# A change to a kernel

A Trainium2 kernel in raw Bass. Each change is traced through the code before it is run; then its result is given, and at the end why.

## The inputs

From the reference program:

~~~python
D_MODEL = 1024
BATCH = 1
SEQ = 512
DEPTH = 2
N_A = DEPTH // 2
N_B = DEPTH - N_A
N_HEADS = 16
HEAD_DIM = D_MODEL // N_HEADS
D_FF = 4 * D_MODEL
CONV_W = 3
Q_BLOCK = 128
N_MOD = 6
EPS = 1e-6
kernel_name = "yoco_shortconv_fox_adaln_trunk"
_drawn_inputs = setup_inputs
def setup_inputs(seed: int = 0) -> dict:
    key = jax.random.key(seed)
    ks = jax.random.split(key, 24)
    D, H, hd, FF = D_MODEL, N_HEADS, HEAD_DIM, D_FF
    nrm = lambda k, shape, s: jax.random.normal(k, shape, jnp.float32) * s
    gain = lambda k, shape: 1.0 + 0.05 * jax.random.normal(k, shape, jnp.float32)
    return {
        "x": nrm(ks[0], (BATCH, SEQ, D), 1.0),
        "c": nrm(ks[1], (BATCH, D), 1.0),
        "ada_w": nrm(ks[2], (DEPTH, D, N_MOD * D), 0.5 * D ** -0.5),
        "ada_b": nrm(ks[3], (DEPTH, N_MOD * D), 0.1),
        "norm_mix_g": gain(ks[4], (DEPTH, D)),
        "norm_mlp_g": gain(ks[5], (DEPTH, D)),
        "sc_w_in": nrm(ks[6], (N_A, D, 3 * D), D ** -0.5),
        "sc_conv": nrm(ks[7], (N_A, CONV_W, D), CONV_W ** -0.5),
        "sc_w_out": nrm(ks[8], (N_A, D, D), D ** -0.5),
        "kv_norm_g": gain(ks[9], (D,)),
        "w_kv": nrm(ks[10], (D, 2 * D), D ** -0.5),
        "k_norm_g": gain(ks[11], (hd,)),
        "w_f": nrm(ks[12], (D, H), 0.5 * D ** -0.5),
        "b_f": jax.random.uniform(ks[13], (H,), jnp.float32, 1.0, 6.0),
        "q_w": nrm(ks[14], (N_B, D, D), D ** -0.5),
        "q_norm_g": gain(ks[15], (N_B, hd)),
        "o_w": nrm(ks[16], (N_B, D, D), D ** -0.5),
        "mlp_w1": nrm(ks[17], (DEPTH, D, FF), D ** -0.5),
        "mlp_w2": nrm(ks[18], (DEPTH, FF, D), FF ** -0.5),
    }
def setup_inputs(seed=0):
    import zlib
    import numpy as np
    out = dict(_drawn_inputs(seed))
    spreads = {}
    factors = {'kv_norm_g': 8.0, 'k_norm_g': 8.0, 'w_f': 8.0, 'q_norm_g': 8.0}
    for name, (base, spread) in spreads.items():
        noise = np.random.default_rng([zlib.crc32(name.encode()), seed]).standard_normal(out[name].shape)
        drawn = base * np.exp(spread * noise) if base else spread * noise
        out[name] = __import__('jax').numpy.asarray(drawn.astype(out[name].dtype))
    for name, factor in factors.items():
        out[name] = (out[name] * factor).astype(out[name].dtype)
    return out
~~~

## The kernel

This version passes the check below. Parts that the changes do not touch are left out, as marked.

~~~python
from contextlib import ExitStack
import concourse.bass as bass
from concourse import mybir
F32 = mybir.dt.float32
F32R = mybir.dt.float32r
BF16 = mybir.dt.bfloat16
ALU = mybir.AluOpType
ACT = mybir.ActivationFunctionType
AX_X = mybir.AxisListType.X
P = 128
D = 1024
T = 512
KT = D // P
TT = T // P
FF = 4 * D
CH = FF // D
HEADS = 16
# ... lines 18 to 22 left out
WIN = 0
WOUT = WIN + 3 * KT
MLP0 = WOUT + KT
KVQ = MLP0 + 2 * CH * KT
OUT = KVQ + 3 * KT
MLP1 = OUT + KT
BLOCKS = MLP1 + 2 * CH * KT
GROUP = 4
# ... lines 31 to 34 left out
KVQ_BANK = {"q": 0, "k": 1, "v": 2}
MISC = 3
R_C, R_MIX, R_MLP, R_CONV, R_KV, R_KN, R_QN = 0, 8, 24, 40, 64, 72, 73
ROWS = 74
# ... lines 39 to 44 left out
def yoco_trunk(nc, x_in, c_in, ada_w, ada_b, norm_mix_g, norm_mlp_g, sc_w_in, sc_conv, sc_w_out,
# ... lines 46 to 71 left out
    h_hi, h_lo = stacked(region_h, [("h_hi", act3, F32R), ("h_lo", act3, F32R)])
    region_g = region(2 * size(act3, F32))
    g_hi, g_lo = stacked(region_g, [("g_hi", act3, F32R), ("g_lo", act3, F32R)])
# ... lines 75 to 85 left out
    o_hi, o_lo = stacked(region_o, [("o_hi", act3, F32R), ("o_lo", act3, F32R)])
# ... lines 87 to 91 left out
    wf_hi, wf_lo, wf_raw, fg_u, fg_l, fg_a, fg_b, fg_p = stacked(region_o, [
# ... lines 93 to 97 left out
    w_hi = new("w_hi", [P, 2, KT, P], F32R)
    w_lo = new("w_lo", [P, 2, KT, P], F32R)
    rms = new("rms", [P, T], F32)
    ssum = new("ssum", [P, T], F32)
    ta = new("ta", [P, 2, T], F32)
    tb = new("tb", [P, 2, T], F32)
    tc = new("tc", [P, 2, T], F32)
    ty = new("ty", [P, 2, T], F32)
    tv = new("tv", [P, T], F32)
    ident = new("ident", [P, P], F32)
    ones = new("ones", [P, P], F32)
# ... lines 109 to 115 left out
    cols = new("cols", [P, ROWS], F32)
    ada_bias = new("ada_bias", [P, 2 * NMOD * KT], F32)
    mod = new("mod", [P, 2 * NMOD * KT], F32)
    gains = new("gains", [P, 4, KT], F32)
# ... lines 120 to 122 left out
    eps_col = new("eps_col", [P, 1], F32)
# ... lines 124 to 128 left out
    def mcol(layer, part, j):
        k = (layer * NMOD + part) * KT
        return mod[:, k + j:k + j + 1] if isinstance(j, int) else mod[:, bass.ds(j + k, 1)]
# ... lines 132 to 135 left out
    with ExitStack() as ctx:
        bank = [ctx.enter_context(nc.psum_tensor(f"bank{i}", [P, T], F32)) for i in range(8)]
        def sem(name):
            return ctx.enter_context(nc.semaphore(name))
        rows_in = sem("rows_in")
        x_loaded = sem("x_loaded")
        wf_loaded = sem("wf_loaded")
# ... lines 143 to 156 left out
        ada_pool = sem("ada_pool")
        ada_turned = sem("ada_turned")
        ada_red = sem("ada_red")
        mod_ok = sem("mod_ok")
# ... lines 161 to 166 stand in the diff
        norm_v = sem("norm_v")
        norm_ok = sem("norm_ok")
        xn_ok = sem("xn_ok")
        hf_ok = sem("hf_ok")
        hh_ok = sem("hh_ok")
        h_ok = sem("h_ok")
        hi_ok = sem("hi_ok")
        lo_ok = sem("lo_ok")
        pe_done = sem("pe_done")
        bank_free = sem("bank_free")
# ... lines 177 to 182 left out
        g_ok = sem("g_ok")
# ... lines 184 to 194 left out
        wf_hi_ok = sem("wf_hi_ok")
        wf_ok = sem("wf_ok")
        wf_zero = sem("wf_zero")
        fg_pe = sem("fg_pe")
# ... lines 199 to 211 left out
        o_hi_ok = sem("o_hi_ok")
        o_ok = sem("o_ok")
        y_turned = sem("y_turned")
        y_ok = sem("y_ok")
# ... lines 216 to 222 stand in the diff
        C_IDENT, C_EPS, C_ONES, C_IDENT_B, C_MASK, C_HEAD, C_PICK, C_NEG_F = 1, 2, 3, 4, 5, 7, 8, 9
        @block.sync
        def _(sp):
            def rows(first, src):
# ... lines 227 to 259 left out
            def mlp(layer, first):
                w1 = mlp_w1[layer].rearrange("(k p) n -> p k n", p=P)
                w2 = mlp_w2[layer].rearrange("(k p) n -> p k n", p=P)
                with sp.Fori(0, CH) as c:
                    pairs(KT * c + first // 2, KT // 2,
                          lambda i: w1[:, :, bass.ds(c * D + i * (2 * P), 2 * P)])
                    pairs(KT * c + (first + KT) // 2, KT // 2,
                          lambda i: w2[:, bass.ds(c * KT, KT), bass.ds(i * (2 * P), 2 * P)])
# ... lines 268 to 274 left out
            for (kind, j), b in BLOCK_OF.items():
                half, slot = b % 2, b // 2 % 2
# ... lines 277 to 291 left out
        def _(pool):
            steps = [0]
            def link(ins):
                steps[0] += 1
                ins.then_inc(pool_step, 1)
                pool.wait_ge(pool_step, steps[0])
# ... lines 298 to 313 left out
            def load(i):
                layer, k, c0, n = todo[i]
# ... lines 316 to 321 left out
            after(pool.affine_select(out=mask_b[:], in_=mask_b[:], compare_op=ALU.is_ge, fill=MASKED,
                                     base=0, pattern=[[-1, P]], channel_multiplier=1), consts)
# ... lines 324 to 328 left out
            for part in range(3):
                one = pool.affine_select(out=pick[:], in_=pick[:], compare_op=ALU.not_equal, fill=1.0,
                                         base=-32 * part, pattern=[[-1, HEADS], [0, P]],
# ... lines 332 to 365 left out
            half = T // 2
# ... lines 367 to 369 left out
            src, dst, shift = fg_a, fg_b, 1
            while shift < T:
                add = pool.tensor_tensor(dst[:, half:], src[:, half:],
                                         src[:, half - shift:half + T - shift], ALU.add)
                link(add)
                src, dst, shift = dst, src, 2 * shift
            f = src[:, half:]
            link(pool.tensor_copy(neg_f[0:HEADS, :], f))
            link(pool.tensor_tensor(fg_u[:], f, neg_f[0:HEADS, :], ALU.subtract))
            link(pool.tensor_copy(neg_f[32:32 + HEADS, :], fg_u[:]))
            link(pool.tensor_copy(fg_p[:], fg_u[:]))
            pool.tensor_tensor(neg_f[64:64 + HEADS, :], fg_u[:], fg_p[:], ALU.subtract).then_inc(fg_ok, 1)
# ... lines 382 to 395 stand in the diff
                    pe.wait_ge(bank_free, 4 * g + jj - 3)
                b, s, out = 4 * g + jj, jj % 2, bank[jj]
                if between:
                    part_of(b, s, out, hi, lo, range(0, 4), ready)
                    between()
                    last = part_of(b, s, out, hi, lo, range(4, KT), ready)
                else:
                    last = part_of(b, s, out, hi, lo, range(KT), ready)
                last.then_inc(pe_done, 1)
            def layer(first, n, hi, lo, ready):
# ... lines 406 to 414 stand in the diff
                        pe.wait_ge(ada_red, n - 3)
                    for i in range(4):
                        c = (ADA_ORDER[n] % ADA_L1) * 4 + i
                        t = turn(bank[4 + n % 4][:, i * P:(i + 1) * P], ada_acc[:, c * P:(c + 1) * P], ident[:])
                    t.then_inc(ada_turned, 1)
# ... lines 420 to 425 left out
            for j in range(KT):
                if j >= 4:
                    pe.wait_ge(x_ok, j - 3)
# ... lines 429 to 435 stand in the diff
            ada_turn(0, ADA_HALF)
            pe.wait_ge(x_ok, KT)
            first_h = lambda k: pe.wait_ge(h_ok, H_MIX0 + k + 1)
            for jj in range(2):
                part_of(jj, jj, bank[jj], h_hi, h_lo, range(0, KT // 2), first_h if jj == 0 else None)
            pe.wait_ge(ada_used, 2 * KT)
            ada_turn(ADA_HALF, ADA_GATE)
            for jj in range(2):
                part_of(jj, jj, bank[jj], h_hi, h_lo, range(KT // 2, KT), first_h if jj == 0 else None).then_inc(pe_done, 1)
            for jj in range(2, GROUP):
                dense(0, jj, h_hi, h_lo)
            layer(1, 3 * KT // GROUP - 1, h_hi, h_lo, None)
            pe.wait_ge(ada_pool, KT)
            ada_turn(ADA_GATE, ADA_MLP)
            for jj in range(GROUP):
# ... lines 451 to 483 stand in the diff
                    if j >= 2:
                        pe.wait_ge(y_ok, j - 1)
                    for t in range(TT):
# ... lines 487 to 500 stand in the diff
                hi, lo = (g_hi, g_lo) if kind == "q" else (h_hi, h_lo)
                last = part_of(b, b % 2, bank[KVQ_BANK[kind]], hi, lo, tiles, ready)
                if tiles[-1] == KT - 1:
                    last.then_inc(pe_done, 1)
# ... lines 505 to 513 left out
            def logits(h):
                hi, lo = q_pad[h % 2]
# ... lines 516 to 540 left out
            def output(h):
# ... lines 542 to 548 left out
                def add(v, kt, t, first=False, end=False):
# ... lines 550 to 552 left out
                for kt in range(1, TT):
                    add(v_hi, kt, pt_hi)
                    add(v_hi, kt, pt_lo)
                    add(v_lo, kt, pt_hi)
                add(v_hi, 0, pt_lo)
# ... lines 558 to 573 stand in the diff
            kvq("q", 0, EARLY, lambda k: pe.wait_ge(h_ok, H_Q + k + 1))
            pe.wait_ge(hn_v, 1)
            v_turn(0)
            kvq("q", 0, LATE, lambda k: pe.wait_ge(h_ok, H_Q + k + 1))
# ... lines 578 to 581 left out
            for i in range(KT):
# ... lines 583 to 605 left out
                if nxt < KT:
                    kvq("v", nxt, range(0, 3))
                turn_probs(2 * i + 1)
                if nxt < KT:
                    kvq("v", nxt, range(3, KT))
# ... lines 611 to 619 stand in the diff
        def _(act):
            steps = [0]
            go = nc.scalar.activation
            def link(ins):
                steps[0] += 1
                ins.then_inc(act_step, 1)
                act.wait_ge(act_step, steps[0])
            def split(g, jj):
                g, jj = g + jj // GROUP, jj % GROUP
                s, pair = jj % 2, jj // 2
                if isinstance(g, int) and 4 * g + jj in BLOCK_OF.values() and s:
                    act.wait_ge(half_in[pair], 16 * (g - KVQ // 4) + 16)
                else:
                    act.wait_ge(raw_in[pair], 16 * g + 16)
                if not isinstance(g, int) or 4 * g + jj >= 2:
                    act.wait_ge(pe_done, 4 * g + jj - 1)
                go(w_hi[:, s, :, :], raw[:, pair, :, s * P:(s + 1) * P], ACT.Copy).then_inc(hi_ok, 1)
            def groups(first, n, step, written_out=False):
                if written_out:
                    for j in range(n * GROUP):
                        step(first + j // GROUP, j % GROUP, j)
                    return
                with act.Fori(0, n) as i:
                    for jj in range(GROUP):
                        step(i + first, jj, 4 * i + jj)
            def square_tile(m, j, s):
# ... lines 646 to 663 stand in the diff
            for j in range(KT):
                act.wait_ge(x_turned, j + 1)
                go(x[:, j, :], bank[j % 4][:], ACT.Copy).then_inc(x_ok, 1)
# ... lines 667 to 673 stand in the diff
                if j % (KT // 2) == 0:
                    act.wait_ge(mod_ok, M_HALF if j == 0 else M_MIX0)
                h_tile(H_MIX0 + j, j, h_hi, gains[:, 0, j:j + 1], mcol(0, 0, j))
            def step_cg(g, jj, j):
                split(g, jj + 2)
                act.wait_ge(pe_done, 4 * g + jj + 1)
                go(z[:, bass.ds(j, 1), CONV - 1:] if not isinstance(j, int) else z[:, j:j + 1, CONV - 1:],
                   bank[jj][:].rearrange("p (a t) -> p a t", a=1), ACT.Copy).then_inc(bank_free, 1)
            def step_xv(g, jj, j):
                split(g, jj + 2)
            def step_bg(g, jj, j):
                act.wait_ge(bank_free, 4 * g + jj - 1)
                z_t = z[:, bass.ds(j, 1), CONV - 1:] if not isinstance(j, int) else z[:, j:j + 1, CONV - 1:]
                go(ta[:, jj % 2, :].rearrange("p (a t) -> p a t", a=1), z_t, ACT.Copy,
                   scale=col(cols, j + (R_CONV + 2 * KT))).then_inc(conv0, 1)
                split(g, jj + 2)
                act.wait_ge(bank_free, 4 * g + jj + 1)
                go(tile3(g_hi, j), tb[:, jj % 2, :], ACT.Copy).then_inc(g_hi_ok, 1)
# ... lines 692 to 710 stand in the diff
                        act.wait_ge(pe_done, 4 * g + jj + 1)
                        act.wait_ge(bank_free, 4 * g + jj)
                        act.wait_ge(g_ok, KT * c + j + (g_base - 1))
                        go(ta[:, jj % 2, :], bank[jj][:], ACT.Relu).then_inc(bank_free, 1)
                        act.wait_ge(bank_free, 4 * g + jj + 1)
                        go(tile3(g_hi, j), ta[:, jj % 2, :], ACT.Square).then_inc(g_hi_ok, 1)
                    return step
                def step_down(g, jj, j):
                    split(g, jj + 2)
                def step_final(g, jj, j):
                    if j < KT - 2:
                        split(g, jj + 2)
                    if j:
                        y_tile(j - 1)
                def y_tile(j):
                    act.wait_ge(y_turned, j + 1)
                    go(y_rows[:, j, :, :], bank[4 + j % 2][:].rearrange("p (t f) -> p t f", f=P),
                       ACT.Copy).then_inc(y_ok, 1)
                g0 = first // GROUP
                with act.Fori(0, CH - 1) as c:
                    groups(4 * c + g0, 2, step_up(c))
                    groups(4 * c + (g0 + 2), 2, step_down)
                c = CH - 1
                groups(4 * c + g0, 2, step_up(c))
                act.wait_ge(g_ok, g_base + KT * CH)
                if final:
# ... lines 737 to 750 stand in the diff
            link(go(fg_l[:], fg_l[:], ACT.Exp, scale=-1.0))
            go(fg_l[:], fg_l[:], ACT.Ln, bias=ones[0:HEADS, 0:1]).then_inc(fg_act, 1)
            def after_block(kind, j):
                b = BLOCK_OF[kind, j] + 2
                split(b // GROUP, b % GROUP)
            def head_square(kind, j):
                act.wait_ge(pe_done, BLOCK_OF[kind, j] + 1)
# ... lines 758 to 788 left out
            def q_high(h):
                half = h % 2
# ... lines 791 to 795 left out
            def exponentials(h):
                for i, qt in enumerate(Q_TILES):
# ... lines 798 to 804 left out
                    go(probs[:, P_OFF[qt]:P_OFF[qt] + n], bank[at_bank][:, c0:c0 + n], ACT.Exp,
                       bias=neg_max[:, s:s + 1], accum_out=p_sum[:, s:s + 1]).then_inc(exp_ok, 1)
            def probs_high(h):
                for i in range(3):
# ... lines 809 to 812 left out
                    go(pt_hi[:, first:first + n, :],
                       bank[4 + i][:, 0:n * P].rearrange("p (b c) -> p b c", c=P),
                       ACT.Copy).then_inc(pt_hi_ok, 1)
            def out_high(h):
# ... lines 817 to 823 stand in the diff
                    h_tile(H_Q + j, j, g_hi, gains[:, 2, j:j + 1], mcol(1, 0, j))
            query_input(0, KT // 2)
            head_square("k", 0)
# ... lines 827 to 838 left out
            for i in range(KT):
# ... lines 840 to 858 left out
                if nxt < KT:
                    k_high(nxt)
                    after_block("k", nxt)
# ... lines 862 to 872 stand in the diff
            tt, stt, ts = nc.vector.tensor_tensor, nc.vector.scalar_tensor_tensor, nc.vector.tensor_scalar
            def link(ins):
                steps[0] += 1
                ins.then_inc(vec_step, 1)
                dve.wait_ge(vec_step, steps[0])
            def split(g, jj):
                g, jj = g + jj // GROUP, jj % GROUP
                s, pair = jj % 2, jj // 2
                dve.wait_ge(hi_ok, 4 * g + jj + 1)
                tt(w_lo[:, s, :, :], raw[:, pair, :, s * P:(s + 1) * P], w_hi[:, s, :, :],
                   ALU.subtract).then_inc(lo_ok, 1)
            def groups(first, n, step, written_out=False, j0=0):
                if written_out:
                    for j in range(n * GROUP):
                        step(first + j // GROUP, j % GROUP, j0 + j)
                    return
                with dve.Fori(0, n) as i:
                    for jj in range(GROUP):
                        step(i + first, jj, 4 * i + jj)
            def add_square(m, s):
                dve.wait_ge(sq_ok, m + 1)
                if not isinstance(m, int) or m:
                    dve.wait_ge(ss_ok, m)
                tt(ssum[:], ssum[:], tb[:, s, :], ALU.add).then_inc(ss_ok, 1)
            def refine_start(dst, y):
                link(stt(out=dst, in0=y, scalar=-0.5, in1=y, op0=ALU.mult, op1=ALU.mult))
# ... lines 899 to 916 stand in the diff
                for j in range(first, last):
# ... lines 918 to 923 stand in the diff
                    dve.wait_ge(ada_turned, n + 1)
                    nc.vector.tensor_reduce(mod[:, 4 * g:4 * g + 4], bank[4 + n % 4][:].rearrange("p (a b) -> p a b", b=P),
                                            AX_X, ALU.add).then_inc(ada_red, 1)
                dve.wait_ge(ada_red, last)
                for n in range(first, last):
                    part = slice(4 * ADA_ORDER[n], 4 * ADA_ORDER[n] + 4)
                    done = tt(mod[:, part], mod[:, part], ada_bias[:, part], ALU.add)
                link(done)
            def gain(n, layer, part, row, tiles=(0, KT)):
                k = (layer * NMOD + part) * KT
                return stt(out=gains[:, n, tiles[0]:tiles[1]], in0=mod[:, k + tiles[0]:k + tiles[1]], scalar=1.0,
                           in1=cols[:, row + tiles[0]:row + tiles[1]], op0=ALU.add, op1=ALU.mult)
# ... lines 936 to 947 left out
            nc.vector.tensor_copy(cols[:], bank[7][:, 0:ROWS]).then_inc(cols_ok, 1)
# ... lines 949 to 954 left out
            tt(c_act[:], cols[:, R_C:R_C + KT], c_tmp[:], ALU.mult).then_inc(c_ok, 1)
            link(ts(q_gain[:], cols[:, R_QN:R_QN + 1], HD ** -0.5, None, ALU.mult))
            link(nc.vector.memset(ssum[:], 0.0))
            dve.wait_ge(c_ok, 1)
# ... lines 959 to 965 stand in the diff
            gain(0, 0, 1, R_MIX, (0, KT // 2)).then_inc(mod_ok, 1)
            split(0, 0)
            make_h(H_MIX0, h_hi, h_lo, 0, KT // 2)
            split(0, 1)
# ... lines 970 to 972 left out
            gain(0, 0, 1, R_MIX, (KT // 2, KT)).then_inc(mod_ok, 1)
# ... lines 974 to 1001 left out
            def step_proj(layer, part, base):
                def step(g, jj, j):
                    split(g, jj + 2)
                    dve.wait_ge(pe_done, 4 * g + jj + 1)
                    dve.wait_ge(bank_free, 4 * g + jj)
                    stt(out=tile3(x, j), in0=bank[jj][:], scalar=mcol(layer, part, j), in1=tile3(x, j),
                        op0=ALU.mult, op1=ALU.add).then_inc(bank_free, 1)
                    if base:
                        add_square(j + base, jj % 2)
# ... lines 1011 to 1024 stand in the diff
                        split(g, jj + 2)
                        dve.wait_ge(bank_free, 4 * g + jj + 1)
                        tt(tb[:, s, :], ta[:, s, :], ta[:, s, :], ALU.mult).then_inc(g_a, 1)
                        dve.wait_ge(g_a, KT * c + j + (g_base - KT + 1))
                        dve.wait_ge(g_hi_ok, KT * c + j + (g_base + 1))
                        tt(tile3(g_lo, j), tb[:, s, :], tile3(g_hi, j), ALU.subtract).then_inc(g_ok, 1)
                    return step
                def step_final(g, jj, j):
                    if j < KT - 2:
                        split(g, jj + 2)
                    dve.wait_ge(pe_done, 4 * g + jj + 1)
                    dve.wait_ge(bank_free, 4 * g + jj)
                    stt(out=x[:, j, :], in0=bank[jj][:], scalar=mcol(layer, 5, j), in1=x[:, j, :],
                        op0=ALU.mult, op1=ALU.add).then_inc(bank_free, 1)
                g0 = first // GROUP
# ... lines 1040 to 1043 left out
                if final:
                    groups(4 * c + g0, 2, step_up(c))
                    groups(4 * c + g0 + 2, 2, step_final, True)
                    return
                ada_reduce(ADA_L1, ADA_L1 + 4)
# ... lines 1049 to 1063 stand in the diff
            def root_of(kind):
                return (tc[:, 0, :], ty[:, 0, :]) if kind == "q" else (tv[:], ty[:, 1, :])
            def head_norm(kind, j):
                v, y = root_of(kind)
# ... lines 1068 to 1083 left out
            def q_low(h):
                own = slice((h % 2) * HD, (h % 2 + 1) * HD)
                hi, lo = q_pad[h % 2]
# ... lines 1087 to 1147 left out
                    after_block("k", nxt)
                    q_low(2 * nxt + 1)
            out_low(HEADS - 1)
            dve.wait_ge(normed, 2 * KT)
# ... lines 1152 to 1161 stand in the diff
    import numpy as np
    import concourse.bacc as bacc
    from concourse.bass_utils import run_bass_kernel_spmd
    nc = bacc.Bacc("TRN2", target_bir_lowering=False, num_devices=1)
# ... lines 1166 to 1174 left out
~~~

## The check

Each version is built for the chip and then run in the instruction-level simulator with its race detector on. The run must end, and the outputs must be finite and agree with the reference within bounds. A version can fail by a data race, a semaphore race, a deadlock, NaN or inf, wrong values, a read of memory that it has not written, or a refusal by the build. The simulator fills memory that was never written with NaN and refuses most reads of bytes that still belong to an earlier tile.

## Change 1, to the kernel above

~~~diff
--- before.py
+++ after.py
@@ -161,6 +161,9 @@
         x_turned = sem("x_turned")
         x_ok = sem("x_ok")
         sq_ok = sem("sq_ok")
+        half_done = sem("half_done")
+        half_ok = sem("half_ok")
+        sq_half = sem("sq_half")
         ss_ok = sem("ss_ok")
         norm_pe = sem("norm_pe")
         norm_y = sem("norm_y")
@@ -216,7 +219,12 @@
         block = ctx.enter_context(nc.Block())
         G_CONV, G_MLP0 = 0, KT
         G_MLP1 = KT + CH * KT
-        H_MIX0, H_MLP0, H_KV, H_Q, H_MLP1 = 0, 8, 16, 24, 32
+        H_MIX0, H_MLP0, H_KV, H_Q, H_MLP1 = 0, KT, 3 * KT, 5 * KT, 6 * KT
+        HALF = [slice(0, T // 2), slice(T // 2, T)]
+        ALL = slice(0, T)
+        SQ = [0, KT, 2 * KT - 1, 3 * KT - 2]
+        def norm_no(n, half):
+            return 2 * n - 1 + half if n else 0
         ADA_ORDER = [0, 2, 1, 3] + list(range(4, 2 * NMOD * KT // 4))
         ADA_HALF, ADA_GATE, ADA_MLP, ADA_GATE2, ADA_L1, ADA_ALL = 2, 4, 6, 10, 12, 24
         M_HALF, M_MIX0, M_MLP0, M_MIX1 = 1, 2, 3, 4
@@ -382,14 +390,16 @@
         @block.tensor
         def _(pe):
             mm, turn = nc.tensor.matmul, nc.tensor.transpose
-            def part_of(b, s, out, hi, lo, tiles, ready=None):
+            def products(out, weights_hi, weights_lo, hi, lo, k, cols=ALL):
+                mm(out[:, cols], weights_hi, hi[:, k, cols], start=(k == 0), stop=False)
+                mm(out[:, cols], weights_hi, lo[:, k, cols], start=False, stop=False)
+                return mm(out[:, cols], weights_lo, hi[:, k, cols], start=False, stop=(k == KT - 1))
+            def part_of(b, s, out, hi, lo, tiles, ready=None, cols=ALL):
                 pe.wait_ge(lo_ok, b + 1)
                 for k in tiles:
                     if ready:
                         ready(k)
-                    mm(out[:], w_hi[:, s, k, :], hi[:, k, :], start=(k == 0), stop=False)
-                    mm(out[:], w_hi[:, s, k, :], lo[:, k, :], start=False, stop=False)
-                    last = mm(out[:], w_lo[:, s, k, :], hi[:, k, :], start=False, stop=(k == KT - 1))
+                    last = products(out, w_hi[:, s, k, :], w_lo[:, s, k, :], hi, lo, k, cols)
                 return last
             def dense(g, jj, hi, lo, ready=None, between=None):
                 if not isinstance(g, int) or g > 0:
@@ -406,9 +416,37 @@
                 with pe.Fori(0, n) as i:
                     for jj in range(GROUP):
                         dense(i + first, jj, hi, lo, ready if jj == 0 else None)
-            def norm_sum(n):
-                pe.wait_ge(ss_ok, KT * (n + 1))
-                mm(bank[4][:], ones[:], ssum[:], start=True, stop=True).then_inc(norm_pe, 1)
+            def norm_sum(n, half):
+                out, cols = bank[4 + half][:, 0:T // 2], HALF[half]
+                pe.wait_ge(ss_ok, SQ[n] + KT - 1)
+                mm(out, ones[:], ssum[:, cols], start=True, stop=False)
+                pe.wait_ge(sq_half, norm_no(n, half))
+                mm(out, ones[:], tb[:, 1, cols], start=False, stop=True).then_inc(norm_pe, 1)
+            def last_block(b, hi, lo, n):
+                pe.wait_ge(bank_free, b - 3)
+                part_of(b, b % 2, bank[3], hi, lo, range(KT), cols=HALF[0]).then_inc(half_done, 1)
+                part_of(b, b % 2, bank[7], hi, lo, range(0, 3), cols=HALF[1])
+                norm_sum(n, 0)
+                part_of(b, b % 2, bank[7], hi, lo, range(3, KT), cols=HALF[1]).then_inc(pe_done, 1)
+                norm_sum(n, 1)
+            def first_pair(base, targets):
+                def step(which, half, k):
+                    out, weights_hi, weights_lo, done, split_at = targets[which]
+                    pe.wait_ge(h_ok, base + half * KT + k + 1)
+                    if k == 0 and half == 0:
+                        pe.wait_ge(*split_at)
+                    last = products(out, weights_hi(k), weights_lo(k), h_hi, h_lo, k, HALF[half])
+                    if half and k == KT - 1:
+                        last.then_inc(done, 1)
+                lag = 4
+                for half in range(2):
+                    for k in range(KT + lag):
+                        if k < KT:
+                            step(0, half, k)
+                        if k >= lag:
+                            step(1, half, k - lag)
+            def block_target(b, out):
+                return out, lambda k: w_hi[:, b % 2, k, :], lambda k: w_lo[:, b % 2, k, :], pe_done, (lo_ok, b + 1)
             def ada_turn(first, last):
                 for n in range(first, last):
                     if n >= 4:
@@ -429,7 +467,8 @@
                 for t in range(TT):
                     v = turn(bank[j % 4][:, t * P:(t + 1) * P], x_rows[:, t, j * P:(j + 1) * P], ident[:])
                 v.then_inc(x_turned, 1)
-            norm_sum(0)
+            pe.wait_ge(ss_ok, KT)
+            mm(bank[4][:], ones[:], ssum[:], start=True, stop=True).then_inc(norm_pe, 1)
             pe.wait_ge(ada_used, KT)
             pe.wait_ge(norm_v, 1)
             pe.wait_ge(cols_ok, 2)
@@ -451,33 +490,38 @@
                 dense(WOUT // GROUP, jj, g_hi, g_lo, (lambda k: pe.wait_ge(g_ok, G_CONV + k + 1)) if jj == 0 else None)
             pe.wait_ge(ada_pool, 3 * KT)
             ada_turn(ADA_MLP, ADA_GATE2)
-            for jj in range(GROUP):
+            for jj in range(GROUP - 1):
                 dense(WOUT // GROUP + 1, jj, g_hi, g_lo)
+            pe.wait_ge(ada_red, ADA_GATE2)
+            last_block(WOUT + KT - 1, g_hi, g_lo, 1)
+            pe.wait_ge(ada_pool, 4 * KT)
+            pe.wait_ge(bank_free, MLP0)
+            ada_turn(ADA_GATE2, ADA_L1)
             def mlp(first, h_base, g_base, final):
-                def chunk(c, between=None):
-                    g = first // GROUP + 4 * c
-                    layer(g, 2, h_hi, h_lo, lambda k: pe.wait_ge(h_ok, h_base + k + 1))
-                    ready = lambda k: pe.wait_ge(g_ok, g_base + KT * c + k + 1)
-                    if between is None:
-                        layer(g + 2, 2, g_hi, g_lo, ready)
-                        return
-                    for j in range(KT):
-                        dense(g + 2 + j // GROUP, j % GROUP, g_hi, g_lo, ready if j == 0 else None,
-                              between(j - 1) if j else None)
-                with pe.Fori(0, CH - 1) as c:
-                    chunk(c)
-                if final:
-                    chunk(CH - 1, y_turn)
-                    return
-                pe.wait_ge(ada_pool, 7 * KT)
-                ada_turn(ADA_L1, ADA_L1 + 4)
-                g = first // GROUP + 4 * (CH - 1)
-                layer(g, 2, h_hi, h_lo, None)
-                for i in range(2):
-                    ada_turn(ADA_L1 + 4 * (i + 1), ADA_L1 + 4 * (i + 2))
-                    for jj in range(GROUP):
-                        dense(g + 2 + i, jj, g_hi, g_lo,
-                              (lambda k: pe.wait_ge(g_ok, g_base + KT * (CH - 1) + k + 1)) if i + jj == 0 else None)
+                def up(c):
+                    layer(first // GROUP + 4 * c, 2, h_hi, h_lo, None)
+                def down_ready(c):
+                    return lambda k: pe.wait_ge(g_ok, g_base + KT * c + k + 1)
+                g = first // GROUP
+                pe.wait_ge(bank_free, first)
+                first_pair(h_base, [block_target(first + i, bank[i]) for i in range(2)])
+                for jj in range(2, 2 * GROUP):
+                    dense(g + jj // GROUP, jj % GROUP, h_hi, h_lo)
+                layer(g + 2, 2, g_hi, g_lo, down_ready(0))
+                with pe.Fori(1, CH - 1) as c:
+                    up(c)
+                    layer(4 * c + (g + 2), 2, g_hi, g_lo, down_ready(c))
+                if not final:
+                    pe.wait_ge(ada_pool, 7 * KT)
+                    ada_turn(ADA_L1, ADA_L1 + 4)
+                up(CH - 1)
+                ready = down_ready(CH - 1)
+                for j in range(KT if final else KT - 1):
+                    if not final and j % GROUP == 0:
+                        at_group = ADA_L1 + 4 * (j // GROUP + 1)
+                        ada_turn(at_group, at_group + 4)
+                    dense(g + 4 * (CH - 1) + 2 + j // GROUP, j % GROUP, g_hi, g_lo, ready if j == 0 else None,
+                          y_turn(j - 1) if final and j else None)
             def y_turn(j):
                 def go():
                     pe.wait_ge(bank_free, BLOCKS - KT + j + 1)
@@ -487,14 +531,9 @@
                         v = turn(bank[4 + j % 2][:, t * P:(t + 1) * P], x[:, j, t * P:(t + 1) * P], ident[:])
                     v.then_inc(y_turned, 1)
                 return go
-            pe.wait_ge(ada_red, ADA_GATE2)
-            norm_sum(1)
-            pe.wait_ge(norm_v, 2)
-            pe.wait_ge(ada_pool, 4 * KT)
-            ada_turn(ADA_GATE2, ADA_L1)
             mlp(MLP0, H_MLP0, G_MLP0, False)
             pe.wait_ge(ada_red, ADA_ALL)
-            norm_sum(2)
+            last_block(KVQ - 1, g_hi, g_lo, 2)
             EARLY, LATE = range(0, KT // 2), range(KT // 2, KT)
             def kvq(kind, j, tiles, ready=None):
                 b = BLOCK_OF[kind, j]
@@ -558,16 +597,9 @@
                 last = add(v_lo, 0, pt_hi, end=True)
                 last.then_inc(pv_ok, 1)
             pe.wait_ge(consts, C_NEG_F)
-            pe.wait_ge(norm_v, 3)
-            pe.wait_ge(wf_ok, 1)
-            for k in range(KT):
-                pe.wait_ge(h_ok, H_KV + k + 1)
-                mm(bank[7][:], wf_hi[:, k, :], h_hi[:, k, :], start=(k == 0), stop=False)
-                mm(bank[7][:], wf_hi[:, k, :], h_lo[:, k, :], start=False, stop=False)
-                f = mm(bank[7][:], wf_lo[:, k, :], h_hi[:, k, :], start=False, stop=(k == KT - 1))
-            f.then_inc(fg_pe, 1)
             pe.wait_ge(bank_free, KVQ)
-            kvq("k", 0, range(KT))
+            first_pair(H_KV, [(bank[7], lambda k: wf_hi[:, k, :], lambda k: wf_lo[:, k, :], fg_pe, (wf_ok, 1)),
+                              block_target(KVQ, bank[KVQ_BANK["k"]])])
             kvq("v", 0, EARLY)
             head_sum("k", 0)
             kvq("v", 0, LATE)
@@ -611,9 +643,10 @@
             output(HEADS - 1)
             pe.wait_ge(bank_free, OUT)
             pe.wait_ge(v_ok, KT)
-            layer(OUT // GROUP, 2, o_hi, o_lo, lambda k: pe.wait_ge(o_ok, 2 * k + 2))
-            norm_sum(3)
-            pe.wait_ge(norm_v, 4)
+            for j in range(KT - 1):
+                dense(OUT // GROUP + j // GROUP, j % GROUP, o_hi, o_lo,
+                      (lambda k: pe.wait_ge(o_ok, 2 * k + 2)) if j == 0 else None)
+            last_block(OUT + KT - 1, o_hi, o_lo, 3)
             mlp(MLP1, H_MLP1, G_MLP1, True)
             y_turn(KT - 1)()
         @block.scalar
@@ -646,18 +679,36 @@
                 if not isinstance(m, int) or m >= 2:
                     act.wait_ge(ss_ok, m - 1)
                 go(tb[:, s, :], tile3(x, j), ACT.Square).then_inc(sq_ok, 1)
-            def norm_root(n):
-                act.wait_ge(norm_pe, n + 1)
-                link(go(ty[:, 0, :], bank[4][:], ACT.Ln, bias=eps_col[:], scale=1.0 / D))
-                go(ty[:, 0, :], ty[:, 0, :], ACT.Exp, scale=-0.5).then_inc(norm_y, 1)
-                go(tc[:, 0, :], bank[4][:], ACT.Identity, bias=eps_col[:], scale=1.0 / D).then_inc(norm_v, 1)
-            def h_tile(m, j, hi, gain, shift):
+            def norm_root(n, half, cols):
+                act.wait_ge(norm_pe, norm_no(n, half) + 1)
+                sums = bank[4 + half][:, 0:cols.stop - cols.start]
+                link(go(ty[:, 0, cols], sums, ACT.Ln, bias=eps_col[:], scale=1.0 / D))
+                go(ty[:, 0, cols], ty[:, 0, cols], ACT.Exp, scale=-0.5).then_inc(norm_y, 1)
+                go(tc[:, 0, cols], sums, ACT.Identity, bias=eps_col[:], scale=1.0 / D).then_inc(norm_v, 1)
+            def h_tile(m, j, hi, gain, shift, cols=ALL):
                 act.wait_ge(xn_ok, m + 1)
                 if m >= 2:
                     act.wait_ge(h_ok, m - 1)
-                go(ta[:, j % 2, :], tc[:, j % 2, :], ACT.Identity, bias=shift, scale=gain).then_inc(hf_ok, 1)
+                go(ta[:, j % 2, cols], tc[:, j % 2, cols], ACT.Identity, bias=shift, scale=gain).then_inc(hf_ok, 1)
                 act.wait_ge(hf_ok, m + 1)
-                go(hi[:, j, :], ta[:, j % 2, :], ACT.Copy).then_inc(hh_ok, 1)
+                go(hi[:, j, cols], ta[:, j % 2, cols], ACT.Copy).then_inc(hh_ok, 1)
+            def last_square(n, half, b):
+                if half == 0:
+                    act.wait_ge(half_ok, n)
+                    act.wait_ge(ss_ok, SQ[n] + KT - 2)
+                else:
+                    act.wait_ge(bank_free, b + 1)
+                go(tb[:, 1, HALF[half]], x[:, KT - 1, HALF[half]], ACT.Square).then_inc(sq_half, 1)
+            def norm_in_halves(n, b, base, gain, shift):
+                last_square(n, 0, b)
+                norm_root(n, 0, HALF[0])
+                last_square(n, 1, b)
+                for m in range(2 * KT):
+                    if m == 2:
+                        split((b + 2) // GROUP, (b + 2) % GROUP)
+                        norm_root(n, 1, HALF[1])
+                    j = m % KT
+                    h_tile(base + m, j, h_hi, gain(j), shift(j), HALF[m // KT])
             nc.scalar.preload_act_table_set("natural_log_exp_and_others")
             act.wait_ge(cols_ok, 1)
             go(c_tmp[:], cols[:, R_C:R_C + KT], ACT.Exp, scale=-1.0).then_inc(silu_e, 1)
@@ -667,7 +718,7 @@
                 act.wait_ge(x_ok, j + 1)
                 square_tile(j, j, j % 2)
             act.wait_ge(consts, C_EPS)
-            norm_root(0)
+            norm_root(0, 0, ALL)
             for jj in range(2):
                 split(0, jj)
             for j in range(KT):
@@ -692,19 +743,24 @@
             groups(WIN // GROUP, 2, step_cg)
             groups(WIN // GROUP + 2, 2, step_xv)
             groups(WIN // GROUP + 4, 2, step_bg)
-            def step_proj(base):
+            def step_proj(base=None):
                 def step(g, jj, j):
                     split(g, jj + 2)
                     act.wait_ge(bank_free, 4 * g + jj + 1)
                     square_tile(j + base, j, jj % 2)
                 return step
             act.wait_ge(g_ok, G_CONV + KT)
-            groups(WOUT // GROUP, 2, step_proj(KT))
-            norm_root(1)
+            def into_stream(first, n):
+                for j in range(KT - 1):
+                    step_proj(SQ[n])(first // GROUP + j // GROUP, j % GROUP, j)
+                if n == 2:
+                    act.wait_ge(wf_loaded, 16)
+                    act.wait_ge(wf_zero, 2)
+                    go(wf_hi[:, :, 0:HEADS], wf_raw[:], ACT.Copy).then_inc(wf_hi_ok, 1)
+            into_stream(WOUT, 1)
             act.wait_ge(mod_ok, M_MLP0)
-            for j in range(KT):
-                h_tile(H_MLP0 + j, j, h_hi, gains[:, 1, j:j + 1], mcol(0, 3, j))
-            def mlp(first, g_base, ss_base, final):
+            norm_in_halves(1, WOUT + KT - 1, H_MLP0, lambda j: gains[:, 1, j:j + 1], lambda j: mcol(0, 3, j))
+            def mlp(first, g_base, final):
                 def step_up(c):
                     def step(g, jj, j):
                         split(g, jj + 2)
@@ -737,14 +793,9 @@
                     groups(4 * c + g0 + 2, 2, step_final, True)
                     y_tile(KT - 1)
                 else:
-                    groups(4 * c + g0 + 2, 2, step_proj(ss_base), True)
-            mlp(MLP0, G_MLP0, 2 * KT, False)
-            act.wait_ge(wf_loaded, 16)
-            act.wait_ge(wf_zero, 2)
-            go(wf_hi[:, :, 0:HEADS], wf_raw[:], ACT.Copy).then_inc(wf_hi_ok, 1)
-            norm_root(2)
-            for j in range(KT):
-                h_tile(H_KV + j, j, h_hi, cols[:, R_KV + j:R_KV + j + 1], 0.0)
+                    into_stream(first + (2 * CH - 1) * KT, 2)
+            mlp(MLP0, G_MLP0, False)
+            norm_in_halves(2, KVQ - 1, H_KV, lambda j: cols[:, R_KV + j:R_KV + j + 1], lambda j: 0.0)
             act.wait_ge(fg_pe, 1)
             go(fg_u[:], bank[7][0:HEADS, :], ACT.Identity, bias=bf_col[:]).then_inc(fg_act, 1)
             link(go(fg_l[:], bank[7][0:HEADS, :], ACT.Abs, bias=bf_col[:]))
@@ -817,7 +868,7 @@
                 own = slice((h % 2) * HD, (h % 2 + 1) * HD)
                 act.wait_ge(pv_ok, h + 1)
                 go(o_hi[own, h // 2, :], bank[7][own, :], ACT.Copy).then_inc(o_hi_ok, 1)
-            act.wait_ge(ss_ok, 3 * KT)
+            act.wait_ge(norm_pe, norm_no(2, 1) + 1)
             act.wait_ge(mod_ok, M_MIX1)
             def query_input(first, last):
                 for j in range(first, last):
@@ -862,11 +913,9 @@
                     q_high(2 * nxt + 1)
                     v_copy(nxt)
             out_high(HEADS - 1)
-            groups(OUT // GROUP, 2, step_proj(3 * KT))
-            norm_root(3)
-            for j in range(KT):
-                h_tile(H_MLP1 + j, j, h_hi, gains[:, 3, j:j + 1], mcol(1, 3, j))
-            mlp(MLP1, G_MLP1, 4 * KT, True)
+            into_stream(OUT, 3)
+            norm_in_halves(3, OUT + KT - 1, H_MLP1, lambda j: gains[:, 3, j:j + 1], lambda j: mcol(1, 3, j))
+            mlp(MLP1, G_MLP1, True)
         @block.vector
         def _(dve):
             steps = [0]
@@ -899,18 +948,18 @@
             def refine_end(dst, v, y):
                 link(tt(dst, dst, v, ALU.mult))
                 link(stt(out=dst, in0=dst, scalar=1.5, in1=y, op0=ALU.add, op1=ALU.mult))
-            def norm_end(n):
-                dve.wait_ge(norm_y, n + 1)
-                refine_start(rms[:], ty[:, 0, :])
-                dve.wait_ge(norm_v, n + 1)
-                refine_end(rms[:], tc[:, 0, :], ty[:, 0, :])
-            def xn(m, j):
+            def norm_end(n, half, cols):
+                dve.wait_ge(norm_y, norm_no(n, half) + 1)
+                refine_start(rms[:, cols], ty[:, 0, cols])
+                dve.wait_ge(norm_v, norm_no(n, half) + 1)
+                refine_end(rms[:, cols], tc[:, 0, cols], ty[:, 0, cols])
+            def xn(m, j, cols=ALL):
                 if m >= 2:
                     dve.wait_ge(hh_ok, m - 1)
-                tt(tc[:, j % 2, :], x[:, j, :], rms[:], ALU.mult).then_inc(xn_ok, 1)
-            def h_low(m, j, hi, lo):
+                tt(tc[:, j % 2, cols], x[:, j, cols], rms[:, cols], ALU.mult).then_inc(xn_ok, 1)
+            def h_low(m, j, hi, lo, cols=ALL):
                 dve.wait_ge(hh_ok, m + 1)
-                tt(lo[:, j, :], ta[:, j % 2, :], hi[:, j, :], ALU.subtract).then_inc(h_ok, 1)
+                tt(lo[:, j, cols], ta[:, j % 2, cols], hi[:, j, cols], ALU.subtract).then_inc(h_ok, 1)
             def make_h(base, hi, lo, first=0, last=KT):
                 xn(base + first, first)
                 xn(base + first + 1, first + 1)
@@ -918,6 +967,30 @@
                     h_low(base + j, j, hi, lo)
                     if j + 2 < last:
                         xn(base + j + 2, j + 2)
+            def last_tile(half, b, layer, part):
+                cols = HALF[half]
+                if half == 0:
+                    dve.wait_ge(half_done, half_count[0] + 1)
+                    half_count[0] += 1
+                else:
+                    dve.wait_ge(pe_done, b + 1)
+                    dve.wait_ge(bank_free, b)
+                stt(out=x[:, KT - 1, cols], in0=bank[7 if half else 3][:, cols], scalar=mcol(layer, part, KT - 1),
+                    in1=x[:, KT - 1, cols], op0=ALU.mult, op1=ALU.add).then_inc(bank_free if half else half_ok, 1)
+            def norm_in_halves(n, b, base, layer, part):
+                last_tile(0, b, layer, part)
+                norm_end(n, 0, HALF[0])
+                last_tile(1, b, layer, part)
+                for m in range(2):
+                    xn(base + m, m, HALF[0])
+                for m in range(2 * KT):
+                    h_low(base + m, m % KT, h_hi, h_lo, HALF[m // KT])
+                    if m == 1:
+                        split((b + 2) // GROUP, (b + 2) % GROUP)
+                        norm_end(n, 1, HALF[1])
+                    if m + 2 < 2 * KT:
+                        xn(base + m + 2, (m + 2) % KT, HALF[(m + 2) // KT])
+            half_count = [0]
             def ada_reduce(first, last):
                 for n in range(first, last):
                     g = ADA_ORDER[n]
@@ -959,7 +1032,7 @@
             for j in range(KT):
                 add_square(j, j % 2)
                 ada_first_step(0, j)
-            norm_end(0)
+            norm_end(0, 0, ALL)
             dve.wait_ge(x_turned, KT)
             link(nc.vector.memset(z[:, :, 0:CONV - 1], 0.0))
             ada_reduce(0, ADA_HALF)
@@ -1011,14 +1084,21 @@
                 return step
             ada_reduce(ADA_GATE, ADA_MLP)
             link(nc.vector.memset(ssum[:], 0.0))
-            groups(WOUT // GROUP, 1, step_proj(0, 2, KT), True)
-            ada_reduce(ADA_MLP, ADA_GATE2)
-            gain(1, 0, 4, R_MLP).then_inc(mod_ok, 1)
-            groups(WOUT // GROUP + 1, 1, step_proj(0, 2, KT), True, GROUP)
-            norm_end(1)
-            make_h(H_MLP0, h_hi, h_lo)
+            def into_stream(first, n, layer, part, before_second_group=None):
+                for j in range(KT - 1):
+                    if j == GROUP and before_second_group:
+                        before_second_group()
+                    step_proj(layer, part, SQ[n])(first // GROUP + j // GROUP, j % GROUP, j)
+                if n == 2:
+                    dve.wait_ge(wf_hi_ok, 1)
+                    tt(wf_lo[:, :, 0:HEADS], wf_raw[:], wf_hi[:, :, 0:HEADS], ALU.subtract).then_inc(wf_ok, 1)
+            def mlp_gain():
+                ada_reduce(ADA_MLP, ADA_GATE2)
+                gain(1, 0, 4, R_MLP).then_inc(mod_ok, 1)
+            into_stream(WOUT, 1, 0, 2, mlp_gain)
+            norm_in_halves(1, WOUT + KT - 1, H_MLP0, 0, 2)
             ada_reduce(ADA_GATE2, ADA_L1)
-            def mlp(layer, first, g_base, ss_base, final):
+            def mlp(layer, first, g_base, final):
                 def step_up(c):
                     def step(g, jj, j):
                         s = jj % 2
@@ -1049,15 +1129,13 @@
                 gain(2, 1, 1, R_MIX + KT).then_inc(mod_ok, 1)
                 link(nc.vector.memset(ssum[:], 0.0))
                 groups(4 * c + g0, 2, step_up(c))
-                for i in range(2):
-                    ada_reduce(ADA_L1 + 4 * (i + 1), ADA_L1 + 4 * (i + 2))
-                    groups(4 * c + g0 + 2 + i, 1, step_proj(layer, 5, ss_base), True, GROUP * i)
-                link(gain(3, 1, 4, R_MLP + KT))
-            mlp(0, MLP0, G_MLP0, 2 * KT, False)
-            dve.wait_ge(wf_hi_ok, 1)
-            tt(wf_lo[:, :, 0:HEADS], wf_raw[:], wf_hi[:, :, 0:HEADS], ALU.subtract).then_inc(wf_ok, 1)
-            norm_end(2)
-            make_h(H_KV, h_hi, h_lo)
+                ada_reduce(ADA_L1 + 4, ADA_L1 + 8)
+                def rest():
+                    ada_reduce(ADA_L1 + 8, ADA_ALL)
+                    link(gain(3, 1, 4, R_MLP + KT))
+                into_stream(first + (2 * CH - 1) * KT, 2, layer, 5, rest)
+            mlp(0, MLP0, G_MLP0, False)
+            norm_in_halves(2, KVQ - 1, H_KV, 0, 5)
             def after_block(kind, j):
                 b = BLOCK_OF[kind, j] + 2
                 split(b // GROUP, b % GROUP)
@@ -1152,10 +1230,9 @@
             dve.wait_ge(v_copied, KT)
             nc.vector.memset(ssum[:], 0.0).then_inc(bank_free, OUT - KVQ)
             dve.wait_ge(bank_free, OUT)
-            groups(OUT // GROUP, 2, step_proj(1, 2, 3 * KT))
-            norm_end(3)
-            make_h(H_MLP1, h_hi, h_lo)
-            mlp(1, MLP1, G_MLP1, 4 * KT, True)
+            into_stream(OUT, 3, 1, 2)
+            norm_in_halves(3, OUT + KT - 1, H_MLP1, 1, 2)
+            mlp(1, MLP1, G_MLP1, True)
 _INS = ["x", "c", "ada_w", "ada_b", "norm_mix_g", "norm_mlp_g", "sc_w_in", "sc_conv", "sc_w_out",
         "kv_norm_g", "w_kv", "k_norm_g", "w_f", "b_f", "q_w", "q_norm_g", "o_w", "mlp_w1", "mlp_w2"]
 def kernel(**inputs):
~~~

### Trace

1. Hunks in order.
- Semaphores: adds `half_done`, `half_ok`, `sq_half`.
- Constants: H_* are re-based; adds `HALF`, `ALL`, `SQ`, `norm_no`.
- PE helpers: `products` and `part_of` gain `cols`.
- PE norm: `norm_sum(n, half)` on banks 4/5, `last_block` on banks 3/7, and `first_pair`.
- PE start: the norm 0 sum is inlined.
- PE body: WOUT ends in `last_block`; `mlp` is rewritten; blocks 95 and 127 end in `last_block`; the fg product joins `first_pair`.
- ACT: `norm_root`, `h_tile`, `last_square`, `norm_in_halves`, `into_stream`; the wf_hi copy moves earlier; the `query_input` wait becomes `norm_pe`.
- DVE: `norm_end`, `xn`, `h_low` gain columns; adds `last_tile`, `norm_in_halves`, `into_stream`; wf_lo moves earlier.

2. Counters. KT=8, CH=4, so WOUT=24, MLP0=32, KVQ=96, OUT=120, MLP1=128.
- h_ok: norm 0 gives 8, norm 1 gives 16, norm 2 gives 16, Q gives 8. The bases are 0, 8, 24, 40, 48, which matches H_*.
- ss_ok: 8, then 7 per later norm, so bases 0, 8, 15, 22 = SQ. `norm_sum(1)` waits 15, the value after j=6.
- norm_pe: 1 after norm 0. Norm 1 half 0 makes 2, and ACT waits `norm_no(1, 0) + 1` = 2. Norm 3 half 1 waits 7.
- sq_half: 1 and 2 in norm 1, 5 and 6 in norm 3, equal to norm_no.
- half_count makes `half_done` waits 1, 2, 3; `half_ok` waits n.

3. `last_block(31)`. It waits `bank_free` 28, so block 27 has left bank 3. lo_ok 32 comes from the split made at j=5.
- Is bank 7 free? It last held ada turn n=7, and `pe.wait_ge(ada_red, ADA_GATE2)` requires 10. For block 95 the wait is 24, after n=23.
- For block 127, bank 7 held attention output. The OUT blocks waited `o_ok` up to 16, after the ACT and DVE reads of bank 7. Banks 4 and 5 held turned probabilities, consumed before the last output. Closed.

4. Does the half split upset accumulation? Half 0 accumulates in bank 3, half 1 in bank 7, and the sums in banks 4 and 5. `norm_sum(n, 0)` falls inside half 1's open group, but in another bank. PSUM's page in the Trainium skill limits a start flag's clearing to the output's own bank and quadrants, so the open group keeps its bits.

5. Deadlock between three engines in norm 1?
- PE half 0 increments `half_done`; DVE `last_tile(0)` increments `half_ok`; ACT squares and increments `sq_half`; PE sums. DVE then waits norm_y 2, which ACT supplies.
- PE runs the rest of half 1, pe_done 32. DVE `last_tile(1)` waits pe_done 32 and bank_free 31, then makes bank_free 32.
- ACT's second square waits 32; PE's second sum follows. No edge points backward.
- DVE then issues xn(8), xn(9), h_low(8), xn(10), h_low(9), and stops at split 33. ACT does h_tile 8 and 9, then at m=2 split 33 with pe_done 32 already reached, then `norm_root(1, 1)`. DVE resumes; ACT's h_tile 10 needs xn_ok 11, which xn(10) already gave. Mid and last trips repeat the ordinary pipeline up to m=15.

6. Are the scratch slots overwritten too soon?
- tb[:, 1] was last filled at j=5. `act.wait_ge(ss_ok, SQ[n] + KT - 2)` is 14 for n=1: six adds, j=0..5, done. j=6 uses slot 0.
- norm_root half 1 writes tc and ty at columns 256..511, while xn is still in 0..255. xn(base+8) writes tc slot 0 of half 1 only at DVE m=6, after `norm_end(n, 1)` at m=1.
- m parity equals j parity because the bases are even, so the two-slot waits `hh_ok, m - 1` and `h_ok, m - 1` protect tc and ta.
- Square m=22 (n=3, slot 0) waits only ss_ok 21, while slot 0 was read by add 21. ACT had already waited on norm_pe for norm 2, whose sum waits ss_ok 22. That closes it. The same path covers PE's reads of tb and ssum before they are refilled.

7. x tile 7. Each half is read by ACT after `half_ok` or bank_free. DVE's own later read in xn follows norm_y, reached through ACT and PE from those increments, so the read-after-write has a semaphore path and does not rest on queue order.

8. `first_pair`. Blocks 32 and 33 in banks 0 and 1. `bank_free` 32 frees both. Half 0 of both targets ends at k=11 before half 1 begins.
- Does half 1's start in the same bank damage half 0? That skill page says only bits are cleared and data stays; half 0 receives no further product. Safe.
- Target 1 waits lo_ok 34 at k=4, after four half 0 tiles. Split 33 occurs at m=1 on DVE and needs no product of block 32. No cycle. pe_done is raised for 32 then 33.
- Slot 1 of w_hi is rewritten for 33 only at pe_done 32, after both halves of block 31.

9. KV start. The pair is fg in bank 7 and block 96 in bank 1. `bank_free` 96 covers the bank 7 read of block 95. wf_ok comes from DVE `into_stream` at n=2, before `last_tile`; ACT copies wf_hi at the matching place. The waits `wf_loaded` and `wf_zero` travelled with that copy. The pool lines that raise `wf_zero` are left out. fg_pe rises at half 1, k=7, after both columns halves are written. Split 96 is made at j=6 and 97 inside the norm, so `after_block` continues at 98.

10. Ada turns. After block 31 PE turns n=10, 11 into banks 6 and 7; `pe.wait_ge(bank_free, MLP0)` means bank 7 has been read. ACT may still read bank 5, which differs. So dropping `norm_v` 2 costs nothing. In the last chunk turns 16..19 precede j=0 and 20..23 precede j=4; DVE reduces 16..19 before `into_stream` and 20..23 in `rest` at j=4. The order agrees. The MLP gain stands at j=4 and mod_ok 3 precedes ACT's h tiles.

11. Rewritten `mlp`. Chunk 0 is direct, `pe.Fori(1, CH - 1)` runs c=1, 2, then chunk 3. Down waits at c=2 are g_base+16+k+1, and h is complete from `first_pair`. The final layer keeps `y_turn(j - 1)`. For MLP1, bank_free reaches 120 by the memset increment and 128 after OUT.

12. g_hi reuse by the query input: ACT waits norm_pe 5, raised after block 95's second half, so its reads of g_hi are over. H_Q=40 equals the xn_ok reached.

13. Names and operands. `cols` as a parameter hides the SBUF tensor only inside helpers that do not use that tensor; the norm 2 gain lambda sits outside them. 256-column fp32 outputs fit one bank; no new SBUF buffer appears. Three more semaphores join a list only partly printed.

14. Weighing. No printed line gives a fault. The riskiest access is PE's read of tb[:, 1] as a half-width second summand, closed by `pe.wait_ge(sq_half, norm_no(n, half))` and ACT's ss_ok wait. What remains uncertain is omitted waits that could still count the old way. The forecast is a pass.

Verdict before the run: it passes the check (chance of passing: 86 in 100).

### Result

The version passed the check.

## Why change 1 passed

A near version deadlocked:

~~~text
DeadlockException: Deadlock detected!
simulate(): machine quiescent with 47 timeline(s) still parked — deadlock:
  core 0 I-10361: parked on SemWait { wait: SyncWait { sync_type: semaphore, id: 147, ant_name: Some("lo_ok"), wait_mode: sem_ge_reg, wait_value: None, wait_reg: Some("SP_tmp_268") }, receive_overhead_ns: 0 }
  core 0 I-1609: parked on SemWait { wait: SyncWait { sync_type: semaphore, id: 136, ant_name: Some("sq_half"), wait_mode: sem_ge_imm, wait_value: Some(1), wait_reg: None }, receive_overhead_ns: 29 }
~~~

From that version to this one (the hunks that bear on the fault; 3 others are left out):

~~~diff
--- before.py
+++ after.py
@@ -709,4 +706,5 @@
                 for m in range(2 * KT):
                     if m == 2:
+                        split((b + 2) // GROUP, (b + 2) % GROUP)
                         norm_root(n, 1, HALF[1])
                     j = m % KT
@@ -760,5 +758,4 @@
                     act.wait_ge(wf_zero, 2)
                     go(wf_hi[:, :, 0:HEADS], wf_raw[:], ACT.Copy).then_inc(wf_hi_ok, 1)
-                split((first + KT + 1) // GROUP, (first + KT + 1) % GROUP)
             into_stream(WOUT, 1)
             act.wait_ge(mod_ok, M_MLP0)
@@ -990,4 +987,5 @@
                     h_low(base + m, m % KT, h_hi, h_lo, HALF[m // KT])
                     if m == 1:
+                        split((b + 2) // GROUP, (b + 2) % GROUP)
                         norm_end(n, 1, HALF[1])
                     if m + 2 < 2 * KT:
@@ -1095,5 +1093,4 @@
                     dve.wait_ge(wf_hi_ok, 1)
                     tt(wf_lo[:, :, 0:HEADS], wf_raw[:], wf_hi[:, :, 0:HEADS], ALU.subtract).then_inc(wf_ok, 1)
-                split((first + KT + 1) // GROUP, (first + KT + 1) % GROUP)
             def mlp_gain():
                 ada_reduce(ADA_MLP, ADA_GATE2)
~~~

The weak place is the split of block 33, the second block of the MLP pair. ACT's `split` waits `pe_done` for `4 * g + jj - 1`, here 32. That is raised by the last product of the second half of `last_block(31)`, which PE issues only after `norm_sum(n, 0)`. That sum waits `sq_half` 1, and only ACT's `last_square(n, 0, b)` raises it.

The passing version calls the split at `if m == 2:`, after both squares. The second square already waits `bank_free` 32, which DVE raises after `pe_done` 32, so the split's wait is met. DVE's matching split stands at `if m == 1:`, after both `last_tile` calls.

The near version called `split((first + KT + 1) // GROUP, ...)` at the end of `into_stream`, ahead of the first square. ACT then waits for `pe_done` 32 while PE waits for `sq_half` 1, a cycle. DVE would also stop there at `hi_ok` 34, ahead of `last_tile(0)`. The message shows I-1609 parked on `sq_half` with value 1, the first norm in halves. The register wait on `lo_ok` through `SP_tmp_268` is likely the load queue, stalled as a consequence.

The rule comes from the code: a wait placed before the increment that its own producer needs can never be met.

On a chip. No chip run of this version is shown, and a pass in the simulator leaves that open.

The trace in hindsight. The forecast was right. Step 5 decided it: it walked PE, ACT and DVE through `sq_half`, `pe_done` 32 and split 33 in issue order, and that is the cycle in which the near version stopped. Step 8 closed the matching `lo_ok` 34 wait. Step 14 ranked the read of `tb[:, 1]` as riskiest, while the near run points to where the split stands. One count in step 8 is wrong: the `lo_ok` 34 wait comes after five half 0 tiles of the first target (k = 0 to 4), not four, because `step(0, half, k)` is called before `step(1, half, k - lag)`; the conclusion stands.

The result settles for the simulator the doubt about omitted waits that might count the old way, and the unseen pool lines behind `wf_zero` in step 9. Steps 9 and 14 left those partly on unprinted lines.

To carry over. When a block's last product is cut in halves with a norm step between them, check that no weight split waiting on that block's `pe_done` is issued, on either engine, before the work the norm step between the halves needs.
